# A change to a kernel

A Trainium2 kernel in raw Bass. Each change is traced through the code before it is run; then its result is given, and at the end why.

## The inputs

From the reference program:

~~~python
D_MODEL = 1024
BATCH = 1
SEQ = 512
DEPTH = 1
CTX_LEN = 256
GRID_W = 64
EXPAND = 2
D_INNER = EXPAND * D_MODEL
D_FOURIER = D_INNER // 4
FOURIER_GROUP = 64
N_FOURIER_GROUPS = D_FOURIER // FOURIER_GROUP
D_SSD = D_INNER - D_FOURIER
SSD_HEAD_DIM = 64
N_SSD_HEADS = D_SSD // SSD_HEAD_DIM
N_BC_GROUPS = 4
HEADS_PER_GROUP = N_SSD_HEADS // N_BC_GROUPS
D_STATE = 128
CONV_K = 3
CONV_CH = D_SSD + 2 * N_BC_GROUPS * D_STATE
CHUNK = 128
D_PROJ = 2 * D_FOURIER + D_SSD + CONV_CH + 2 * N_SSD_HEADS
PROJ_SPLITS = (D_FOURIER, 2 * D_FOURIER, 2 * D_FOURIER + D_SSD, 2 * D_FOURIER + D_SSD + CONV_CH)
EPS = 1e-6
DEPTH_2 = 2
HEAD_DIM = 64
HG_HEADS = 4
HG_WIDTH = HG_HEADS * HEAD_DIM
HG_CHUNK = 64
ATT_HEADS = 8
ATT_KV_HEADS = 2
ATT_WIDTH = ATT_HEADS * HEAD_DIM
ATT_KV_WIDTH = ATT_KV_HEADS * HEAD_DIM
WINDOW = 128
ROPE_THETA = 10000.0
SG_GROUPS = 4
SG_WIDTH = SG_GROUPS * HEAD_DIM
SG_CHUNK = 128
MIX_WIDTH = HG_WIDTH + ATT_WIDTH + SG_WIDTH
D_FF = 2816
N_NORMS = 8
def setup_inputs(seed=0):
    out = dict(first_inputs(seed))
    for name, value in second_inputs(seed + 1).items():
        if name != "x":
            out[name + "_2"] = value
    return out
def setup_inputs(seed=0):
    import zlib
    import numpy as np
    out = dict(_drawn_inputs(seed))
    spreads = {}
    factors = {'ctx': 8.0,
     'c_ctx': 8.0,
     'conv_b': 4.689,
     'd_skip': 4.04,
     'ssd_norm_w': 2.971,
     'b_fourier': 24.215,
     'attn_sinks_2': 8.0,
     'sg_ln_gain_2': 3.16,
     'hgrn_norm_gain_2': 3.584}
    for name, (base, spread) in spreads.items():
        noise = np.random.default_rng([zlib.crc32(name.encode()), seed]).standard_normal(out[name].shape)
        drawn = base * np.exp(spread * noise) if base else spread * noise
        out[name] = __import__('jax').numpy.asarray(drawn.astype(out[name].dtype))
    for name, factor in factors.items():
        out[name] = (out[name] * factor).astype(out[name].dtype)
    return out
~~~

## The kernel

This version passes the check below. Parts that the changes do not touch are left out, as marked.

~~~python
from contextlib import ExitStack
import numpy as np
import concourse.bass as bass
from concourse import mybir
F32 = mybir.dt.float32
F32R = mybir.dt.float32r
I32 = mybir.dt.int32
U8 = mybir.dt.uint8
ALU = mybir.AluOpType
ACT = mybir.ActivationFunctionType
AX = mybir.AxisListType
P = 128
SEQ = 512
CTX = 256
D = 1024
# ... lines 16 to 18 left out
UNIT = 8
# ... lines 20 to 28 left out
D_FOUR = 512
D_SSD = 1536
HEADS = 24
GROUPS = 4
GRID_W = 64
ROWS = SEQ // GRID_W
FT4 = D_FOUR // P
# ... lines 36 to 47 left out
    first, tile, block, tiles = {}, {}, 0, 0
    for name, n, k in stages:
        first[name], tile[name] = block, tiles
# ... lines 51 to 56 left out
        self.nc, self.ctx, self.counted = nc, ctx, counted
        self.sems, self.n, self.values, self.freed = {}, {}, {}, {}
# ... lines 59 to 63 left out
    def done(self, name, *keys, bank_of=None):
        s = self.sem(name)
        self.n[name] += 1
        for key in keys:
            assert (name, key) not in self.values, (name, key)
            self.values[name, key] = self.n[name]
        if bank_of is not None:
            self.freed[bank_of] = (name, self.n[name])
        return s, 1
    def after(self, name, key):
        if self.counted is None:
            return self.sem(name), 1
        return self.sem(name), self.counted[0][name, key]
# ... lines 77 to 82 left out
C_ID, C_ONE, C_BLK, C_ROT, C_TRI, C_NEGF, C_NEGB = range(0, 7 * P, P)
# ... lines 84 to 86 left out
C_COLS = C_SEL + 1
def fixed_tables():
    p, f = np.arange(P)[:, None], np.arange(P)[None, :]
    table = np.zeros((P, C_COLS), np.float32)
# ... lines 91 to 107 left out
    part = 2 * np.pi * np.outer(c, c) / 64
# ... lines 109 to 123 left out
def build(nc, a, out, counted, stages, blocks=(1, 2)):
    first_block, first_tile, units = stream_plan(stages)
    ctx = ExitStack()
    with ctx:
        ev = Events(nc, ctx, counted)
        done, after, bank_free = ev.done, ev.after, ev.bank_free
        base = -(-nc.sbuf_base // 32) * 32
        def at(name, offset, shape, dt=F32):
            return nc.alloc_sbuf_tensor_at(name, [P, *shape], dt, offset=base + offset)
        def loads(*names):
            return {n: ctx.enter_context(nc.semaphore(f"loaded_{n}")) for n in names}
        KB = 1024
# ... lines 136 to 142 left out
        CONST = 96 * KB
        DYN = CONST + 15 * KB
        table = at("table", CONST, [C_COLS])
# ... lines 146 to 152 left out
        inv_rms = at("inv_rms", CONST + 11 * KB, [SEQ])
        sq_sum = at("sq_sum", CONST + 13 * KB, [SEQ])
        tmp = [at(f"tmp{i}", DYN + 88 * KB + 2 * KB * i, [SEQ]) for i in range(3)]
# ... lines 156 to 161 left out
        MX = DYN + 39 * KB
# ... lines 163 to 166 left out
        k_dec = at("k_dec", MX + 16 * KB, [2, SEQ])
        hg_att = at("hg_att", MX + 20 * KB, [4, SEQ])
        k_tok = at("k_tok", MX + 28 * KB, [2, 4, P])
        v_tok = at("v_tok", MX + 32 * KB, [2, 4, P])
        state = at("state", MX + 36 * KB, [3, 2, P])
        tot = at("tot", MX + 48 * KB, [2, 4])
# ... lines 173 to 182 stand in the diff
        sg_o = at("sg_o", MX + 10 * KB, [2, SEQ])
        ln_sq = at("ln_sq", MX + 14 * KB, [2, SEQ])
        ctx_raw = at("ctx_raw", DYN + 56 * KB, [KT, CTX])
        ctx_hi = at("ctx_hi", DYN + 40 * KB, [KT, CTX], F32R)
# ... lines 187 to 202 left out
        cum = at("cum", CONST + 7 * KB, [SEQ + CTX])
        dft_c = at("dft_c", CONST + 10 * KB, [2 * P])
        u_in = at("u_in", 80 * KB, [FT4, SEQ])
        h0 = [at("h0_f", 88 * KB, [D_SSD]), at("h0_b", DYN + 64 * KB, [D_SSD])]
        dft_t = at("dft_t", 48 * KB, [2, 4, SEQ])
# ... lines 208 to 213 stand in the diff
        decay = [d[:, 0:4 * SEQ].rearrange("p (i t) -> p i t", t=SEQ) for d in decay_all]
        decay_d = [d[:, :].rearrange("p (i t) -> p i t", t=SEQ + P)[:, :, 0:P] for d in decay_all]
        c_dec = [at(f"c_dec{i}", DYN + (76 - 4 * i) * KB, [2, SEQ]) for i in range(2)]
# ... lines 217 to 230 left out
        ident = table[:, C_ID:C_ID + P]
# ... lines 232 to 234 left out
        banks = ctx.enter_context(nc.psum_tensor("banks", [P, 8, SEQ], F32))
        bank = [banks[:, i] for i in range(8)]
        acc = bank[:4]
        norm_bank = bank[4]
        mix_bank = bank[5:]
        turn_bank = [norm_bank, mix_bank[2]]
# ... lines 241 to 273 left out
        def _(act):
# ... lines 275 to 284 left out
            def tile_ready(stage, m, k):
                last = (first_block[stage] + (m + 1) * k - 1) // UNIT
                high_parts(last + SLOTS)
                act.wait_ge(*after("product", (stage, m)))
            def squares(name, q, k, src, bank_of=None):
# ... lines 290 to 292 left out
                act.activation(dst, src, ACT.Square).then_inc(*done(name, (q, k), bank_of=bank_of))
            def norm_in(q, gain):
                for k in range(KT):
                    act.wait_ge(*after("h_new", (q, k)))
# ... lines 297 to 313 stand in the diff
                act.wait_ge(*after("z", (layer, 3)))
                act.activation(gate_b[:, :, :], z[:, 2:4], ACT.Sigmoid)
                act.activation(key_k[:, :, :], z[:, 2:4], ACT.Sigmoid, scale=-1.0).then_inc(*done("hg_sig", layer))
# ... lines 317 to 324 left out
                act.activation(q_dec[:, :, :], q_dec[:, :, :], ACT.Ln).then_inc(*done("hg_ln", layer))
# ... lines 326 to 334 left out
                act.activation(gate_b[:, :, :], gate_b[:, :, :], ACT.Exp).then_inc(*done("hg_exp", (layer, "end")))
                for g in range(2):
                    act.wait_ge(*after("hg_kt", (layer, g)))
                    act.activation(k_tok[:, g], bank[4 + g][:].rearrange("p (n f) -> p n f", f=P), ACT.Copy)\
                        .then_inc(*done("hg_ktok", (layer, g)))
                for g in range(2):
                    act.wait_ge(*after("hg_o", (layer, g)))
# ... lines 342 to 348 stand in the diff
            def attention(layer):
                act.wait_ge(*after("att_vt", layer))
                act.activation(va_tok[:, :, :], mix_bank[2][:].rearrange("p (n f) -> p n f", f=P), ACT.Copy)\
# ... lines 352 to 358 stand in the diff
                                       accum_out=st[:, 3, e:e + 1])
                    act.activation(st[:, 4], st[:, 2], ACT.Exp).then_inc(*done("att_exp", (layer, i)))
                def turned(i):
                    k0 = 1 if i % 4 == 0 else 0
                    act.wait_ge(*after("att_turned", (layer, i)))
                    act.activation(probs_t[i % 2][:, :, k0:], turn_bank[i % 2][:].rearrange(
                        "p (e k f) -> p e k f", e=2, f=P)[:, :, k0:], ACT.Copy).then_inc(*done("att_pt", (layer, i)))
# ... lines 366 to 375 left out
            def gating(layer):
                act.wait_ge(*after("z", (layer, IN_T - 1)))
# ... lines 378 to 384 stand in the diff
                                   ACT.Copy).then_inc(*done("sg_tok", (layer, g)))
# ... lines 386 to 388 left out
            def first_block_act():
                act.dma_start(h[:, :, :], a["x"].rearrange("p (k t) -> p k t", t=SEQ)).then_inc(ld["h"], 16)
                act.dma_start(par1[:, :], a["par1"]).then_inc(ld["par1"], 16)
                act.dma_start(ctx_raw[:, :, :], a["ctx"].rearrange("p (k t) -> p k t", t=CTX)).then_inc(ld["ctx"], 16)
# ... lines 393 to 397 left out
                act.activation(c_hi[:, :, :], c_silu[:, :, :], ACT.Copy).then_inc(*done("c_high", 0))
                high_parts(SLOTS)
                act.wait_ge(ld["h"], 16)
                act.activation(x_sq[:, :, :], h[:, :, :], ACT.Square).then_inc(*done("x_sq", "x"))
# ... lines 402 to 409 stand in the diff
                    act.wait_ge(*after("in_scaled", (k, 0)))
                    act.activation(xhi[:, k], x_scaled[:, k], ACT.Identity, bias=mod[:, k, 0:1])\
# ... lines 412 to 415 left out
                for m in range(IN1A_T):
                    tile_ready("in1a", m, KT)
                    t = first_tile["in1a"] + m
                    if m == DT0:
                        act.activation(dt_raw[:, 0:SEQ], acc[t % 4][:], ACT.Identity, bias=par1[:, P1_DTB:P1_DTB + 1])\
                            .then_inc(*done("dt_raw", 0, bank_of=t))
                        act.activation(dt_raw[:, SEQ:], ctx_bank[0][:, 0:CTX], ACT.Identity,
                                       bias=par1[:, P1_DTB:P1_DTB + 1]).then_inc(*done("dt_raw", 1))
# ... lines 424 to 447 left out
                for i in range(4):
                    act.wait_ge(*after("four_tok", i))
                    b = 4 + 2 * (i % 2)
                    act.activation(four_tok[:, i].rearrange("p (a j) c f -> p a (j c f)", a=2), banks[:, b:b + 2, :], ACT.Copy)\
                        .then_inc(*done("four_tok_out", i))
                for j in range(FT4):
                    act.wait_ge(*after("four", 3))
# ... lines 455 to 472 stand in the diff
                act.dma_start(h[:, :, :], a["x"].rearrange("p (k t) -> p k t", t=SEQ)).then_inc(ld["x_again"], 16)
                act.dma_start(tmp[0][:].bitcast(I32), a["positions"].broadcast_to([P, SEQ])).then_inc(ld["pos"], 16)
                turn_angles()
                for m in range(KT):
# ... lines 477 to 483 stand in the diff
                act.wait_ge(*after("conv", m))
                if m >= C0:
                    act.activation(c_x[:, n], buf[:, 0:SEQ], ACT.Silu, bias=b).then_inc(*done("conv_out", m))
                elif m < XS0:
                    act.activation(b_x[:, n], buf[:, 0:SEQ], ACT.Silu, bias=b)
                    act.activation(buf[:, SEQ:], buf[:, SEQ:], ACT.Silu, bias=b).then_inc(*done("conv_out", m))
                else:
                    act.activation(buf[:, :], buf[:, :], ACT.Silu, bias=b).then_inc(*done("conv_out", m))
# ... lines 492 to 517 left out
            def head(hd):
                rf, rb = bank[2 * (hd % 2)], bank[2 * (hd % 2) + 1]
                e, dg = decay[hd % 2], diag[hd % 2]
                act.wait_ge(*after("ssd_diag", hd))
                if hd >= 2:
                    act.wait_ge(*after("ssd_y", hd - 2))
                for i in range(4):
                    bf, bb = bias_tok[:, i, hd:hd + 1], bias_tok[:, i, HEADS + hd:HEADS + hd + 1]
                    if i < 3:
                        act.activation(e[:, i, (i + 1) * P:], rf[:, (i + 1) * P:], ACT.Exp, bias=bf)
                    if i:
                        act.activation(e[:, i, 0:i * P], rb[:, 0:i * P], ACT.Exp, bias=bb)
# ... lines 530 to 537 stand in the diff
                    act.activation(tmp[t][:], zs[:, 3 * g + t], ACT.Square).then_inc(*done("ssd_sq", (g, t)))
            eps = small[:, 0:1]
            act.dma_start(table[:, :], a["table"]).then_inc(ld["table"], 16)
            act.dma_start(masks_f[:, :, :], a["masks"].rearrange("p (l f) -> p l f", f=P)).then_inc(ld["masks"], 16)
            act.dma_start(par2[:, :, :], a["par2"].rearrange("l p c -> p l c")).then_inc(ld["par2"], 16)
            if 1 not in blocks:
                act.dma_start(tmp[0][:].bitcast(I32), a["positions"].broadcast_to([P, SEQ])).then_inc(ld["pos"], 16)
                act.dma_start(h[:, :, :], a["x"].rearrange("p (k t) -> p k t", t=SEQ)).then_inc(ld["h"], 16)
            act.wait_ge(*after("prepared", "logits"))
            act.activation(small[:, 8:12], small[:, 8:12], ACT.Exp).then_inc(*done("prepared_act", "logits"))
# ... lines 548 to 555 left out
                high_parts(SLOTS)
            for layer in range(DEPTH):
# ... lines 558 to 564 stand in the diff
                            tile_ready(gu, 2 * j + 1, KT)
                            act.wait_ge(*after("gate_scaled", (q, j)))
                            act.activation(tmp[0][:], tmp[0][:], ACT.Silu).then_inc(*done("silu", (q, j)))
                            act.wait_ge(*after("act_formed", (q, j)))
                            act.activation(act_hi[:, j], tmp[1][:], ACT.Copy).then_inc(*done("act_high", (q, j)))
# ... lines 570 to 578 left out
                    else:
# ... lines 580 to 584 left out
                        for m in range(KT):
                            tile_ready(("gate", layer), m, KT)
                            act.wait_ge(*after("gate2_scaled", (layer, m)))
                            act.activation(y_dyn[:, m], tmp[m % 2][:], ACT.Sigmoid)\
                                .then_inc(*done("gate2", (layer, m)))
                        for m in range(KT):
# ... lines 591 to 603 stand in the diff
                    if k > 1:
                        v.wait_ge(*after("sq_added", (name, q, k - 1)))
                    v.tensor_tensor(sq_sum[:], sq_sum[:], tmp[1 + k % 2][:], ALU.add)\
                        .then_inc(*done("sq_added", (name, q, k)))
# ... lines 608 to 614 stand in the diff
                    if k < KT and q_post == "first":
                        v.scalar_tensor_tensor(h[:, k], h[:, k], gain_post[:, k:k + 1], inv_rms[:],
                                               ALU.mult, ALU.mult).then_inc(*done("h_new", (q_pre, k)))
                    elif k < KT and q_post is not None:
                        if k:
                            v.wait_ge(*after("h_new", (q_pre, k - 1)))
# ... lines 621 to 623 left out
                        v.tensor_tensor(h[:, k], h[:, k], tmp[0][:], ALU.add)\
                            .then_inc(*done("h_new", (q_pre, k)))
                    if k and q_pre != "last":
                        v.wait_ge(*after("x_high", (q_pre, k - 1)))
                        v.scalar_tensor_tensor(xlo[:, k - 1], h[:, k - 1], gain_pre[:, k - 1:k],
# ... lines 629 to 636 stand in the diff
                    .then_inc(*done("mix_low", (layer, t)))
            def hgrn(layer):
                v.memset(hg_att[:, :, :], 0.0)
                v.memset(k_dec[:, :, :], 0.0)
# ... lines 641 to 705 left out
                for g in range(2):
                    v.wait_ge(*after("hg_kv", (layer, g)))
                    for n in range(3):
                        for e in range(2):
# ... lines 710 to 713 left out
                            else:
                                v.wait_ge(*after("hg_state", (layer, g, n - 1, e)))
                                v.scalar_tensor_tensor(state[s, n, g, s], state[s, n - 1, g, s],
# ... lines 717 to 723 stand in the diff
                        .then_inc(*done("hg_normed", (layer, g)))
# ... lines 725 to 729 left out
            def attention(layer):
                for i in range(5):
# ... lines 732 to 735 left out
                    v.tensor_tensor(tmp[0][:], zi, cos_t[:], ALU.mult)
                    v.tensor_tensor(tmp[1][:], acc[i % 4][:], sin_t[:], ALU.mult)\
                        .then_inc(*done("att_rot_terms", (layer, i)))
                    v.wait_ge(*after("att_rot_terms", (layer, i)))
# ... lines 740 to 750 stand in the diff
                    v.wait_ge(*after("att_masked", (layer, i)))
                    v.tensor_reduce(st[:, 0], sc[:, :, w0:], AX.X, ALU.max).then_inc(*done("att_max", (layer, i)))
                    v.wait_ge(*after("att_max", (layer, i)))
                    v.tensor_tensor(st[:, 0], st[:, 0], sink, ALU.max).then_inc(*done("att_max2", (layer, i)))
                    v.wait_ge(*after("att_max2", (layer, i)))
                    v.tensor_scalar(st[:, 1], st[:, 0], -1.0, None, ALU.mult)
# ... lines 757 to 763 stand in the diff
                    v.reciprocal(st[:, 6], st[:, 5]).then_inc(*done("att_rden", (layer, i)))
                    v.wait_ge(*after("att_rden", (layer, i)))
                    v.tensor_tensor(sc[:, :, w0:], sc[:, :, w0:], st[:, 6].unsqueeze(2).broadcast_to([P, 2, 2 * P - w0]),
# ... lines 767 to 774 left out
            def gating(layer):
                v.wait_ge(ld[f"mix{layer}"], 16)
                tri = table[:, C_TRI:C_TRI + P].unsqueeze(1).broadcast_to([P, 4, P])
                v.tensor_tensor(sg_w[:, :, :], mixpar[:, M2_SGW:M2_COLS].rearrange("p (g t) -> p g t", t=P), tri,
                                ALU.mult).then_inc(*done("sg_w", layer))
# ... lines 780 to 786 stand in the diff
                                           ALU.mult, ALU.mult).then_inc(*done("ln_out", (layer, g)))
                for g in range(2):
                    v.wait_ge(*after("sg_mixed", (layer, g)))
                    bias = mixpar[:, M2_SGB + g * P:M2_SGB + (g + 1) * P].unsqueeze(1).broadcast_to([P, 4, P])
# ... lines 791 to 798 left out
            def prepare():
                ready = lambda key: v.wait_ge(*after("prepared", key))
# ... lines 801 to 830 left out
            def prepare_angles():
# ... lines 832 to 843 left out
                for name, dst, turn in (("cos", cos_t, 0.25), ("sin", sin_t, 0.0)):
# ... lines 845 to 851 left out
                    src = tmp[2]
                    for n, c in enumerate((c1, c2, c3)):
# ... lines 854 to 856 left out
                        src = dst
# ... lines 858 to 862 left out
            def first_block_dve():
# ... lines 864 to 871 stand in the diff
                    .then_inc(*done("mod", 0))
                v.wait_ge(*after("mod", 0))
                v.scalar_tensor_tensor(in_scale[:, :, :], mod[:, KT:2 * KT], 1.0,
                                       par1[:, P1_NORM:P1_NORM + KT].unsqueeze(2).broadcast_to([P, KT, 2]),
                                       ALU.add, ALU.mult).then_inc(*done("in_scale", 0))
                v.wait_ge(*after("in_scale", 0))
                v.wait_ge(*after("inverse", "ctx"))
                def lows(k):
                    for c, (src, hi, lo) in enumerate(((x_scaled, xhi, xlo), (ctx_scaled, ctx_hi, ctx_lo))):
                        v.wait_ge(*after("in_high", (k, c)))
                        v.scalar_tensor_tensor(lo[:, k], src[:, k], mod[:, k, c:c + 1], hi[:, k].bitcast(F32),
                                               ALU.add, ALU.subtract).then_inc(*done("in_low", (k, c)))
# ... lines 884 to 894 left out
                for d in range(2):
                    if d:
                        v.wait_ge(*after("state", (0, GROUPS - 1)))
# ... lines 898 to 903 left out
                for j in range(FT4):
                    v.wait_ge(*after("four_high", j))
                    v.tensor_tensor(four_lo[:, j], bank[4 + j], four_hi[:, j].bitcast(F32), ALU.subtract)\
                        .then_inc(*done("four_low", j))
                for m in range(FT4):
                    t = first_tile["four"] + m
# ... lines 910 to 924 stand in the diff
                    v.wait_ge(*after("mix1_high", t))
                    v.tensor_tensor(mix1_lo(t), mix1(t), mix1_hi(t).bitcast(F32), ALU.subtract)\
# ... lines 927 to 938 left out
            def convolve(m):
# ... lines 940 to 945 left out
                src = acc[t % 4][:].rearrange("p (y x) -> p y x", x=GRID_W)
                dst = buf[:, 0:SEQ].rearrange("p (y x) -> p y x", x=GRID_W)
                v.tensor_scalar(dst, src, w[:, 4:5], None, ALU.mult).then_inc(*done("conv_tap", (m, 4)))
                last = 4
# ... lines 950 to 1005 left out
            def masked_diagonals(hd):
                v.wait_ge(*after("ssd_rows", hd))
                for d, neg in enumerate((C_NEGF, C_NEGB)):
                    ins = v.tensor_tensor(diag[hd % 2][:, d], bank[2 * (hd % 2) + d].rearrange("p (i f) -> p i f", f=P),
                                          table[:, neg:neg + P].unsqueeze(1).broadcast_to([P, 4, P]), ALU.add)
                ins.then_inc(*done("ssd_diag", hd))
            def head(hd):
                e, ed, dg = decay[hd % 2], decay_d[hd % 2], diag[hd % 2]
                v.wait_ge(*after("ssd_exp", hd))
                v.tensor_tensor(ed, ed, dg[:, 1], ALU.add).then_inc(*done("ssd_sum", hd))
                v.wait_ge(*after("ssd_sum", hd))
                if hd % 6 == 0:
                    v.wait_ge(*after("cbt", (hd // 6, 3)))
                v.tensor_tensor(e[:, :, :], e[:, :, :], cbt[:, :, :], ALU.mult).then_inc(*done("ssd_cb", hd))
                v.wait_ge(*after("ssd_cb", hd))
                v.scalar_tensor_tensor(ed, ident.unsqueeze(1).broadcast_to([P, 4, P]), par1[:, P1_D + hd:P1_D + hd + 1],
                                       ed, ALU.mult, ALU.add).then_inc(*done("ssd_m", hd))
                v.wait_ge(*after("ssd_row_exp", hd))
                cd = c_dec[hd % 2][:, :, :]
                v.tensor_tensor(cd, cd, c_x[:, hd // 6].unsqueeze(1).broadcast_to([P, 2, SEQ]), ALU.mult)\
                    .then_inc(*done("ssd_c", hd))
            def gate_tile(t):
# ... lines 1028 to 1034 stand in the diff
                                           ALU.mult, ALU.mult).then_inc(*done("mix1", FT4 + t))
            prepare()
# ... lines 1037 to 1111 left out
        def _(pe):
# ... lines 1113 to 1148 left out
            def hgrn(layer):
# ... lines 1150 to 1179 left out
                for g in range(2):
                    pe.wait_ge(*after("hg_state", (layer, g, 2, 1)))
                    for n in range(4):
# ... lines 1183 to 1186 left out
                        for e in range(2):
                            s = slice(64 * e, 64 * e + 64)
                            mm = pe.matmul(acc[2 + g][s, cs], v_tok[:, g, n, s], hg_att[:, 2 * g + e, cs],
# ... lines 1190 to 1193 left out
            def attention(layer):
# ... lines 1195 to 1200 left out
                def score(i):
                    t, n = divmod(i, 4)
                    if i == 0:
                        pe.wait_ge(*after("att_roped", (layer, 4)))
                    if i >= 2:
                        pe.wait_ge(*after("att_masked", (layer, i - 2)))
                    w0 = P if n == 0 else 0
                    for e in range(2):
                        s = slice(64 * e, 64 * e + 64)
                        mm = pe.matmul(acc[2 * (i % 2) + e][:, w0:2 * P], z[s, 8 + t, n * P:(n + 1) * P],
                                       z[s, 12, (n - 1) * P + w0:(n + 1) * P], start=True, stop=True)
                    mm.then_inc(*done("att_scores", (layer, i)))
                def turn_probs(i):
                    pe.wait_ge(*after("att_probs", (layer, i)))
                    if i >= 2:
                        pe.wait_ge(*after("att_pt", (layer, i - 2)))
# ... lines 1217 to 1223 stand in the diff
                    pe.wait_ge(*after("att_pt", (layer, i)))
                    if n == 0 and t >= 2:
                        pe.wait_ge(*after("mix_low", (layer, 2 + t - 2)))
                    k0 = 1 if n == 0 else 0
                    for e in range(2):
                        s = slice(64 * e, 64 * e + 64)
                        for k in range(k0, 2):
                            mm = pe.matmul(mix_bank[t % 2][s, n * P:(n + 1) * P], va_tok[:, n - 1 + k, s],
# ... lines 1232 to 1244 stand in the diff
                for g in range(2):
                    mm = pe.matmul(mix_bank[0][:], ones, z[:, 16 + g], start=(g == 0), stop=(g == 1))
                mm.then_inc(*done("ln_mean", layer))
                sum_features((layer, "ln"), after("ln_sq", layer), mix_bank[1][:], [ln_sq[:, 0], ln_sq[:, 1]])
# ... lines 1249 to 1253 left out
                for g in range(2):
                    for n in range(4):
                        for e in range(2):
                            s, f = slice(64 * e, 64 * e + 64), (2 * g + e) * 64
                            mm = pe.matmul(mix_bank[2 * g][s, n * P:(n + 1) * P], sg_tok[:, n, f:f + 64], sg_w[:, 2 * g + e],
                                           start=True, stop=True)
                    mm.then_inc(*done("sg_mixed", (layer, g)))
            def first_block_pe():
# ... lines 1262 to 1264 left out
                for m in range(ADA_T):
# ... lines 1266 to 1268 left out
                    for k in range(KT):
# ... lines 1270 to 1272 left out
                        mm = pe.matmul(dst, w_l, c_hi[:, k], start=False, stop=(k == KT - 1))
# ... lines 1274 to 1286 left out
            def in_tile(stage, m, with_ctx):
                t, u = first_tile[stage] + m, first_block[stage] // UNIT + m
                dst, cdst = acc[t % 4][:], ctx_bank[m % 2][:, 0:CTX]
                if counted and t - 4 >= ADA_T:
                    pe.wait_ge(*bank_free(t - 4))
# ... lines 1292 to 1298 stand in the diff
                        pe.wait_ge(*after("in_low", (k, 1)))
                    w_h, w_l = whi[:, u % SLOTS, k], wlo[:, u % SLOTS, k]
                    first, last = k == 0, k == KT - 1
                    pe.matmul(dst, w_h, xhi[:, k], start=first, stop=False)
# ... lines 1303 to 1307 left out
                    mm = pe.matmul(dst, w_l, xhi[:, k], start=False, stop=last)
                mm.then_inc(*done("product", ("unit", u), (stage, m)))
            def turn_conv(m):
# ... lines 1311 to 1316 left out
                for i in range(2):
                    mm = pe.transpose(mix_bank[2][:, i * P:(i + 1) * P], buf[:, SEQ + i * P:SEQ + (i + 1) * P], ident)
                mm.then_inc(*done("conv_turned", m))
            def states():
# ... lines 1321 to 1323 left out
                for i in range(2):
                    mm = pe.transpose(bank[5][:, i * P:(i + 1) * P], dt[1][:, SEQ + i * P:SEQ + (i + 1) * P], ident)
                mm.then_inc(*done("dt_turned", 0))
                for d in range(2):
                    pe.wait_ge(*after("ctx_weighted", d))
                    for g in range(GROUPS):
                        if d:
                            pe.wait_ge(*after("h0", (0, g)))
                        for i in range(2):
                            mm = pe.matmul(bank[4 + g][:, 0:384], ctx_b_tok[:, i, g * P:(g + 1) * P],
                                           ctx_weighted[:, i, g * 384:(g + 1) * 384], start=(i == 0), stop=(i == 1))
                        mm.then_inc(*done("state", (d, g)))
            def fourier():
                pe.wait_ge(ld["dft_c"], 16)
                pe.wait_ge(*after("h0", (1, GROUPS - 1)))
                for i in range(4):
                    if i >= 2:
                        pe.wait_ge(*after("four_tok_out", i - 2))
                    for j in range(FT4):
                        mm = pe.matmul(bank[4 + 2 * (i % 2) + j // 2][:, (j % 2) * 2 * P:(j % 2 + 1) * 2 * P],
                                       u_in[:, j, i * P:(i + 1) * P], dft_c[:, :], start=True, stop=True)
                    mm.then_inc(*done("four_tok", i))
                pe.wait_ge(*after("four_tok_out", 3))
                pe.wait_ge(ld["dft_t"], 16)
                for j in range(FT4):
                    for n in range(8):
                        c, i = n % 2, n // 2
                        mm = pe.matmul(bank[4 + j], four_tok[:, i, j, c], dft_t[:, c, i], start=(n == 0), stop=(n == 7))
                    mm.then_inc(*done("four", j))
            def ssd():
                def rows(hd):
# ... lines 1355 to 1365 stand in the diff
                        if i >= 2:
                            pe.wait_ge(*after("cbt", (g, i - 2)))
                        elif i == 0 and g:
                            pe.wait_ge(*after("ssd_cb", 6 * g - 1))
                        pe.matmul(bank[6 + i % 2], b_x[:, g, i * P:(i + 1) * P], c_x[:, g], start=True, stop=True)\
                            .then_inc(*done("cb", (g, i)))
                def y(hd):
# ... lines 1373 to 1380 left out
                    for d in range(2):
                        mm = pe.matmul(dst, h0[d][:, s], c_dec[hd % 2][:, d], start=False, stop=(d == 1))
                    mm.then_inc(*done("ssd_y", hd))
                def group_sum(g):
                    sum_features(("ssd", g), after("ssd_sq", (g, 2)), bank[6], [tmp[t][:] for t in range(3)])
# ... lines 1386 to 1394 stand in the diff
                    if hd % 6 == 5 and hd + 1 < HEADS:
                        cb((hd + 1) // 6)
                group_sum(GROUPS - 1)
            pe.wait_ge(ld["table"], 16)
# ... lines 1399 to 1419 left out
def blocks_of(w, rows=None):
# ... lines 1421 to 1505 left out
~~~

## The check

Each version is built for the chip and then run in the instruction-level simulator with its race detector on. The run must end, and the outputs must be finite and agree with the reference within bounds. A version can fail by a data race, a semaphore race, a deadlock, NaN or inf, wrong values, a read of memory that it has not written, or a refusal by the build. The simulator fills memory that was never written with NaN and refuses most reads of bytes that still belong to an earlier tile. The race detector takes semaphore waits and drains, with what follows from them, as order. Queue order serves between TensorE's matmuls and transposes, except in the row-tile case below; on another engine it does not order a compute instruction's write after an earlier compute instruction's read, whatever the distance. It also counts as data races, when nothing orders them, two engines on one PSUM bank and 32-partition quadrant, reads included; two matmuls from different row tiles of one tiling mode into one bank and quadrant; and two Pool instructions in which different Q7 cores both read or both write the same 16 partitions, the cores being counted from each operand's start partition. A wait on an engine's compute instruction covers its earlier compute instructions. Most reads of SBUF or PSUM bytes last written under another tensor's name are refused, padding included.

## Change 1, to the kernel above

~~~diff
--- before.py
+++ after.py
@@ -173,10 +173,10 @@
         e_tot = at("e_tot", MX + 48 * KB + 32, [2, 4])
         hg_o = at("hg_o", MX + 40 * KB, [2, SEQ])
         va_tok = at("va_tok", MX, [4, P])
-        scores = [at(f"scores{i}", MX + 2 * KB * (1 + i), [2, 2 * P]) for i in range(2)]
+        scores = [at(f"scores{i}", MX + 2 * KB * (8 + i), [2, 2 * P]) for i in range(3)]
         probs_t = [at(f"probs_t{i}", MX + 2 * KB * (3 + i), [2, 2, P]) for i in range(2)]
         att_o = [at(f"att_o{i}", MX + 2 * KB * (5 + i), [SEQ]) for i in range(2)]
-        stat = [at(f"stat{i}", MX + 14 * KB + 64 * i, [7, 2]) for i in range(2)]
+        stat = [at(f"stat{i}", MX + 14 * KB + 64 * i, [7, 2]) for i in range(3)]
         ln_x = at("ln_x", MX, [2, SEQ])
         sg_tok = at("sg_tok", MX + 4 * KB, [4, 2 * P])
         sg_w = at("sg_w", MX + 8 * KB, [4, P])
@@ -208,6 +208,9 @@
         four_tok = at("four_tok", 64 * KB, [4, FT4, 2, P])
         four_hi = at("four_hi", 80 * KB, [FT4, SEQ], F32R)
         four_lo = at("four_lo", DYN + 71 * KB, [FT4, SEQ], F32R)
+        cum_hi = at("cum_hi", 80 * KB, [SEQ], F32R)
+        cum_lo = at("cum_lo", 82 * KB, [SEQ], F32R)
+        ident_r = at("ident_r", 84 * KB, [P], F32R)
         cbt = at("cbt", 48 * KB, [4, SEQ])
         diag = [at(f"diag{i}", (56 + 4 * i) * KB, [2, 4, P]) for i in range(2)]
         decay_all = [at(f"decay{i}", (64 + 8 * i) * KB, [4 * (SEQ + P)]) for i in range(2)]
@@ -297,17 +300,20 @@
                     act.activation(xhi[:, k], h[:, k], ACT.Copy, scale=gain[:, k:k + 1])\
                         .then_inc(*done("x_high", (q, k)))
                     squares("h_sq", q, k, h[:, k])
-            def root(key, n, src=None, dst=None):
+            def inverse_root(key, n, src=None, dst=None):
+                dst = inv_rms[:] if dst is None else dst
                 act.wait_ge(*after("summed", key))
-                act.activation(inv_rms[:] if dst is None else dst, norm_bank[:] if src is None else src,
-                               ACT.Sqrt, scale=1.0 / n, bias=eps).then_inc(*done("root", key))
+                act.activation(dst, norm_bank[:] if src is None else src, ACT.Ln, scale=1.0 / n, bias=eps)\
+                    .then_inc(*done("log", key))
+                act.wait_ge(*after("log", key))
+                act.activation(dst, dst, ACT.Exp, scale=-0.5).then_inc(*done("inverse", key))
             def y_out(stage, q, k, y):
                 for m in range(KT):
                     tile_ready(stage, m, k)
                     t = first_tile[stage] + m
                     act.activation(y[:, m], acc[t % 4][:], ACT.Copy).then_inc(*done("y_copied", (q, m)))
                     squares("y_sq", q, m, acc[t % 4][:], bank_of=t)
-                root(("post", q), D)
+                inverse_root(("post", q), D)
             def mix_high(layer, t, src):
                 act.activation(xhi[:, t], src, ACT.Copy).then_inc(*done("mix_high", (layer, t)))
             def hgrn(layer):
@@ -342,7 +348,7 @@
                     act.activation(hg_o[:, g], acc[2 + g][:], ACT.Copy).then_inc(*done("hg_o_copied", (layer, g)))
                     act.activation(diff[:, g], acc[2 + g][:], ACT.Square).then_inc(*done("hg_o_sq", (layer, g)))
                 for g in range(2):
-                    root((layer, "hg", g), 64, mix_bank[g][:], k_dec[:, g])
+                    inverse_root((layer, "hg", g), 64, mix_bank[g][:], k_dec[:, g])
                 for g in range(2):
                     act.wait_ge(*after("mix_out", (layer, g)))
                     mix_high(layer, g, hg_o[:, g])
@@ -352,7 +358,7 @@
                     .then_inc(*done("att_vtok", layer))
                 def exps(i):
                     w0 = P if i % 4 == 0 else 0
-                    st, sc = stat[i % 2], scores[i % 2]
+                    st, sc = stat[i % 3], scores[i % 3]
                     act.wait_ge(*after("att_shift", (layer, i)))
                     for e in range(2):
                         act.activation(sc[:, e, w0:], sc[:, e, w0:], ACT.Exp, bias=st[:, 1, e:e + 1],
@@ -378,7 +384,7 @@
                 act.activation(z[:, 14:18], z[:, 14:18], ACT.Gelu_apprx_tanh).then_inc(*done("gelu", layer))
                 act.wait_ge(*after("ln_x", layer))
                 act.activation(ln_sq[:, :, :], ln_x[:, :, :], ACT.Square).then_inc(*done("ln_sq", layer))
-                root((layer, "ln"), 2 * P, mix_bank[1][:], tmp[0][:])
+                inverse_root((layer, "ln"), 2 * P, mix_bank[1][:], tmp[0][:])
                 for g in range(2):
                     act.wait_ge(*after("sg_vt", (layer, g)))
                     act.activation(sg_tok[:, :, g * P:(g + 1) * P], acc[g][:].rearrange("p (n f) -> p n f", f=P),
@@ -402,8 +408,8 @@
                 act.wait_ge(ld["ctx"], 16)
                 act.activation(ctx_sq[:, :, :], ctx_raw[:, :, :], ACT.Square).then_inc(*done("x_sq", "ctx"))
                 act.wait_ge(*after("eps", 0))
-                root("x", D)
-                root("ctx", D, mix_bank[0][:, 0:CTX], sq_sum[:, 0:CTX])
+                inverse_root("x", D)
+                inverse_root("ctx", D, mix_bank[0][:, 0:CTX], sq_sum[:, 0:CTX])
                 for m in range(ADA_T):
                     tile_ready("ada", m, KT)
                 for k in range(KT):
@@ -455,18 +461,21 @@
                     act.activation(four_hi[:, j], bank[4 + j], ACT.Copy).then_inc(*done("four_high", j))
                 for m in range(FT4):
                     tile_ready("four", m, FT4)
+                act.activation(cum_hi[:], cum[:, 0:SEQ], ACT.Copy)
+                act.activation(ident_r[:], ident, ACT.Copy).then_inc(*done("cum_high", 0))
                 for g in range(GROUPS):
-                    for i in range(4):
-                        act.wait_ge(*after("cb", (g, i)))
-                        act.activation(cbt[:, i], bank[6 + i % 2], ACT.Copy).then_inc(*done("cbt", (g, i)))
                     for hd in range(6 * g, 6 * g + 6):
                         head(hd)
+                        if hd % 6 == 0:
+                            for i in range(4):
+                                act.wait_ge(*after("cb", (g, i)))
+                                act.activation(cbt[:, i], bank[6 + i % 2], ACT.Copy).then_inc(*done("cbt", (g, i)))
                         if hd % 6 == 1 and g:
                             group_squares(g - 1)
                         if hd % 6 == 2 and g:
-                            root(("ssd", g - 1), 3 * P, bank[6], inv_rms[:])
+                            inverse_root(("ssd", g - 1), 3 * P, bank[6], inv_rms[:])
                 group_squares(GROUPS - 1)
-                root(("ssd", GROUPS - 1), 3 * P, bank[6], inv_rms[:])
+                inverse_root(("ssd", GROUPS - 1), 3 * P, bank[6], inv_rms[:])
                 for t in range(MIX_T):
                     act.wait_ge(*after("mix1", MIX_T - 1))
                     act.activation(mix1_hi(t), mix1(t), ACT.Copy).then_inc(*done("mix1_high", t))
@@ -477,7 +486,7 @@
                     tile_ready("out1", m, MIX_T)
                     act.wait_ge(*after("residual", m))
                     squares("res_sq", "first", m, h[:, m])
-                root("first", D)
+                inverse_root("first", D)
             def conv_out(m):
                 n = m - B0 if m < XS0 else m - XS0 if m < C0 else m - C0
                 buf, b = conv[m % 2], par1[:, P1_CB + m - B0:P1_CB + m - B0 + 1]
@@ -530,8 +539,8 @@
                     act.activation(e[:, i, i * P:(i + 1) * P], dg[:, 0, i], ACT.Exp, bias=bf)
                     ins = act.activation(dg[:, 1, i], dg[:, 1, i], ACT.Exp, bias=bb)
                 ins.then_inc(*done("ssd_exp", hd))
-                act.activation(c_dec[hd % 2][:, 0], rf, ACT.Exp)
-                act.activation(c_dec[hd % 2][:, 1], rb, ACT.Exp).then_inc(*done("ssd_row_exp", hd))
+                act.activation(c_dec[hd % 2][:, :, :], banks[:, 2 * (hd % 2):2 * (hd % 2) + 2], ACT.Exp)\
+                    .then_inc(*done("ssd_row_exp", hd))
             def group_squares(g):
                 for t in range(3):
                     act.wait_ge(*after("ssd_gated", 3 * g + t))
@@ -558,7 +567,7 @@
                 for s in range(4):
                     q = (layer, s)
                     norm_in(q, par2[:, layer, P2_NORM + 16 * s:P2_NORM + 16 * s + KT])
-                    root(("pre", q), D)
+                    inverse_root(("pre", q), D)
                     if s in (0, 2):
                         gu = ("gu", layer, s // 2)
                         for j in range(FT):
@@ -591,13 +600,10 @@
                             tile_ready(("proj", layer), m, PLE_T)
                             act.wait_ge(*after("y_formed", (q, m)))
                             squares("y_sq", q, m, y_dyn[:, m])
-                        root(("post", q), D)
+                        inverse_root(("post", q), D)
             high_parts(units)
         @block.vector
         def _(v):
-            def inverse(key, dst):
-                v.wait_ge(*after("root", key))
-                v.reciprocal(dst, dst).then_inc(*done("inverse", key))
             def sq_add(name, q, k):
                 v.wait_ge(*after(name, (q, k)))
                 if k:
@@ -608,7 +614,6 @@
             def boundary(q_post, y, q_pre, gain_post, gain_pre):
                 if q_post is not None:
                     post = q_post if q_post == "first" else ("post", q_post)
-                    inverse(post, inv_rms[:])
                 for k in range(KT + 1):
                     if k == 0 and q_post is not None:
                         v.wait_ge(*after("inverse", post))
@@ -629,8 +634,6 @@
                                                xhi[:, k - 1].bitcast(F32), ALU.mult, ALU.subtract)\
                             .then_inc(*done("x_low", (q_pre, k - 1)))
                         sq_add("h_sq", q_pre, k - 1)
-                if q_pre != "last":
-                    inverse(("pre", q_pre), inv_rms[:])
             def mix_low(layer, t, src):
                 v.wait_ge(*after("mix_high", (layer, t)))
                 v.tensor_tensor(xlo[:, t], src, xhi[:, t].bitcast(F32), ALU.subtract)\
@@ -717,7 +720,6 @@
                                                        e_tot[s, g, n:n + 1], kv, ALU.mult, ALU.add)\
                                     .then_inc(*done("hg_state", (layer, g, n, e)))
                 for g in range(2):
-                    inverse((layer, "hg", g), k_dec[:, g])
                     v.wait_ge(*after("inverse", (layer, "hg", g)))
                     v.wait_ge(*after("hg_o_copied", (layer, g)))
                     v.tensor_tensor(hg_o[:, g], hg_o[:, g], k_dec[:, g], ALU.mult)\
@@ -740,11 +742,11 @@
                     v.tensor_tensor(zi, tmp[0][:], tmp[1][:], ALU.add).then_inc(*done("att_roped", (layer, i)))
                 def shifts(i):
                     t, w0 = i // 4, P if i % 4 == 0 else 0
-                    st, sc = stat[i % 2], scores[i % 2]
+                    st, sc = stat[i % 3], scores[i % 3]
                     sink = par2[:, layer, P2_SINK + 2 * t:P2_SINK + 2 * t + 2]
                     v.wait_ge(*after("att_scores", (layer, i)))
-                    if i >= 2:
-                        v.wait_ge(*after("att_turned", (layer, i - 2)))
+                    if i >= 3:
+                        v.wait_ge(*after("att_turned", (layer, i - 3)))
                     mask = table[:, C_AMASK + w0:C_AMASK + 2 * P].unsqueeze(1).broadcast_to([P, 2, 2 * P - w0])
                     v.scalar_tensor_tensor(sc[:, :, w0:], banks[:, 2 * (i % 2):2 * (i % 2) + 2, w0:2 * P],
                                            SCALE, mask, ALU.mult, ALU.add).then_inc(*done("att_masked", (layer, i)))
@@ -757,7 +759,7 @@
                     v.tensor_tensor(st[:, 2], sink, st[:, 0], ALU.subtract).then_inc(*done("att_shift", (layer, i)))
                 def probabilities(i):
                     w0 = P if i % 4 == 0 else 0
-                    st, sc = stat[i % 2], scores[i % 2]
+                    st, sc = stat[i % 3], scores[i % 3]
                     v.wait_ge(*after("att_exp", (layer, i)))
                     v.tensor_tensor(st[:, 5], st[:, 3], st[:, 4], ALU.add).then_inc(*done("att_den", (layer, i)))
                     v.wait_ge(*after("att_den", (layer, i)))
@@ -780,7 +782,6 @@
                 v.wait_ge(*after("ln_mean", layer))
                 v.scalar_tensor_tensor(ln_x[:, :, :], mix_bank[0][:].unsqueeze(1).broadcast_to([P, 2, SEQ]), -1.0 / (2 * P),
                                        z[:, 16:18], ALU.mult, ALU.add).then_inc(*done("ln_x", layer))
-                inverse((layer, "ln"), tmp[0][:])
                 v.wait_ge(*after("inverse", (layer, "ln")))
                 for g in range(2):
                     v.scalar_tensor_tensor(ln_x[:, g], ln_x[:, g], par2[:, layer, P2_LN + g:P2_LN + g + 1], tmp[0][:],
@@ -864,8 +865,6 @@
                 v.wait_ge(*after("c_high", 0))
                 v.tensor_tensor(c_lo[:, :, :], c_silu[:, :, :], c_hi[:, :, :].bitcast(F32), ALU.subtract)\
                     .then_inc(*done("c_low", 0))
-                inverse("x", inv_rms[:])
-                inverse("ctx", sq_sum[:, 0:CTX])
                 v.wait_ge(*after("product", ("ada", ADA_T - 1)))
                 v.tensor_tensor(mod[:, :, :], bank[7][:, 0:2 * ADA_T].rearrange("p (m c) -> p m c", c=2),
                                 par1[:, P1_ADA:P1_ADA + ADA_T].unsqueeze(2).broadcast_to([P, ADA_T, 2]), ALU.add)\
@@ -910,15 +909,19 @@
                     v.wait_ge(*after("product", ("four", m)))
                     v.scalar_tensor_tensor(zf[:, m], acc[t % 4][:], par1[:, P1_BF + m:P1_BF + m + 1], zf[:, m],
                                            ALU.add, ALU.mult).then_inc(*done("mix1", m, bank_of=t))
-                for hd in range(HEADS + 1):
-                    if hd < HEADS:
-                        masked_diagonals(hd)
-                    if hd:
-                        head(hd - 1)
-                        if (hd - 1) % 2 and hd > 2:
-                            gate_tile((hd - 1) // 2 - 1)
-                        if (hd - 1) % 6 == 3 and hd > 6:
-                            group_norm((hd - 1) // 6 - 1)
+                v.wait_ge(*after("cum_high", 0))
+                v.tensor_tensor(cum_lo[:], cum[:, 0:SEQ], cum_hi[:].bitcast(F32), ALU.subtract)\
+                    .then_inc(*done("cum_low", 0))
+                masked_diagonals(0)
+                masked_diagonals(1)
+                for hd in range(HEADS):
+                    head(hd)
+                    if hd + 2 < HEADS:
+                        masked_diagonals(hd + 2)
+                    if hd % 2 and hd > 1:
+                        gate_tile(hd // 2 - 1)
+                    if hd % 6 == 3 and hd > 6:
+                        group_norm(hd // 6 - 1)
                 gate_tile(ST - 1)
                 group_norm(GROUPS - 1)
                 for t in range(MIX_T):
@@ -1028,7 +1031,6 @@
                 v.wait_ge(*after("ssd_y", 2 * t + 1))
                 v.tensor_tensor(zs[:, t], zs[:, t], bank[4 + t % 2], ALU.mult).then_inc(*done("ssd_gated", t))
             def group_norm(g):
-                inverse(("ssd", g), inv_rms[:])
                 v.wait_ge(*after("inverse", ("ssd", g)))
                 for t in range(3 * g, 3 * g + 3):
                     v.scalar_tensor_tensor(zs[:, t], zs[:, t], par1[:, P1_SSD + t:P1_SSD + t + 1], inv_rms[:],
@@ -1217,7 +1219,7 @@
                     for e in range(2):
                         for k in range(1 if i % 4 == 0 else 0, 2):
                             c = (2 * e + k) * P
-                            mm = pe.transpose(turn_bank[i % 2][:, c:c + P], scores[i % 2][:, e, k * P:(k + 1) * P], ident)
+                            mm = pe.transpose(turn_bank[i % 2][:, c:c + P], scores[i % 3][:, e, k * P:(k + 1) * P], ident)
                     mm.then_inc(*done("att_turned", (layer, i)))
                 def values(i):
                     t, n = divmod(i, 4)
@@ -1232,13 +1234,15 @@
                                            probs_t[i % 2][:, e, k], start=(k == k0), stop=(k == 1))
                     mm.then_inc(*done("att_o", (layer, "part", i), *([(layer, t)] if n == 3 else [])))
                 pe.wait_ge(*after("att_vtok", layer))
-                for i in range(16 + 2):
+                score(0)
+                score(1)
+                for i in range(16 + 1):
+                    if i + 2 < 16:
+                        score(i + 2)
                     if i < 16:
-                        score(i)
-                    if 1 <= i <= 16:
-                        turn_probs(i - 1)
-                    if i >= 2:
-                        values(i - 2)
+                        turn_probs(i)
+                    if i:
+                        values(i - 1)
             def gating(layer):
                 pe.wait_ge(*after("gelu", layer))
                 pe.wait_ge(*after("mix_low", (layer, 5)))
@@ -1292,7 +1296,7 @@
                 if with_ctx and m >= 2:
                     pe.wait_ge(*(after("dt_raw", 1) if m == 2 else after("conv", m - 2)))
                 elif with_ctx and m == 0:
-                    pe.wait_ge(*after("root", "ctx"))
+                    pe.wait_ge(*after("inverse", "ctx"))
                 pe.wait_ge(unit_split, u + 1)
                 for k in range(KT):
                     if m == 0 and stage == "in1a":
@@ -1355,11 +1359,12 @@
                     if hd >= 2:
                         pe.wait_ge(*after("ssd_row_exp", hd - 2))
                     elif hd == 0:
-                        pe.wait_ge(*after("mix1", FT4 - 1))
+                        pe.wait_ge(*after("cum_low", 0))
                     for d in range(2):
-                        r = C_ID + d * HEADS + hd
-                        mm = pe.matmul(bank[2 * (hd % 2) + d], table[:, r:r + 1].broadcast_to([P, P]), cum[:, 0:SEQ],
-                                       start=True, stop=True)
+                        r = d * HEADS + hd
+                        one_row = ident_r[:, r:r + 1].broadcast_to([P, P])
+                        for n, part in enumerate((cum_hi, cum_lo)):
+                            mm = pe.matmul(bank[2 * (hd % 2) + d], one_row, part[:], start=(n == 0), stop=(n == 1))
                     mm.then_inc(*done("ssd_rows", hd))
                 def cb(g):
                     for i in range(4):
@@ -1386,9 +1391,10 @@
                 pe.wait_ge(*after("four_low", 3))
                 cb(0)
                 rows(0)
+                rows(1)
                 for hd in range(HEADS):
-                    if hd + 1 < HEADS:
-                        rows(hd + 1)
+                    if hd + 2 < HEADS:
+                        rows(hd + 2)
                     if hd % 6 == 2 and hd > 6:
                         group_sum(hd // 6 - 1)
                     y(hd)
~~~

### Trace

1. The hunks in order, without judgement.
   - Allocation: `scores` goes from two buffers at MX+2 KB to three at MX+16, 18 and 20 KB. `stat` goes from two to three.
   - Allocation: new `cum_hi` (80 KB), `cum_lo` (82 KB) and `ident_r` (84 KB), all F32R.
   - ACT: `root` becomes `inverse_root`, an Ln, a wait on "log", then an Exp that increments "inverse". Callers in y_out, hgrn, gating, block 1, ssd, the layers and "first" follow.
   - ACT attention uses `stat[i % 3]`, `scores[i % 3]`.
   - ACT ssd: adds writes of `cum_hi` and `ident_r` ("cum_high"). The four `cbt` copies of a group move from before the group's heads to after the first one, `head(6g)`.
   - ACT `head`: one Exp over two banks replaces two for `c_dec`.
   - DVE: `inverse` and its calls are removed.
   - DVE: attention indices go mod 3, with the wait on `att_turned` i-3.
   - DVE ssd: `cum_low` is added. The head loop now runs `masked_diagonals` two ahead.
   - PE: `turn_probs` reads `scores[i % 3]`. The attention loop issues `score` two ahead.
   - PE: `in_tile` waits on ("inverse", "ctx"). `rows` becomes two F32R matmuls for each `d`. `ssd` issues `rows` two ahead.

2. Scores placement. Each buffer is 2·256·4 = 2 KB, so the three fill MX+16 to MX+22 KB, over `k_dec` (16–20) and the start of `hg_att` (20–28). Is `k_dec` still being read when scores[0] is written? The reader is DVE's `hg_o *= k_dec`. The writer is DVE's `att_masked` 0, which waits on `att_scores` 0. That waits on PE for `att_roped` 4, a DVE increment issued after hgrn's work, so the read is covered. `hg_att` is read by PE before `hg_o`, and DVE waited on "hg_o_copied", which follows it. Later `ln_sq` (14–18 KB) overlaps scores[0] and `stat`. ACT writes it after `ln_x`, which waits on `ln_mean`, issued on PE after the wait on `mix_low` 5, the last attention tile.

3. Scores contents and rotation. For i=0, w0=128, so columns 128–255 of both halves are written, and PE transposes k=1 only. i=1 and i=2 write buffers 1 and 2 in full. i=3 reuses buffer 0 after `att_turned` 0. i=4 has w0=128 and uses buffer 1, again reading only that part. i=15 uses buffer 0. `stat` takes 3·64 = 192 bytes from MX+14 KB, clear of the scores.

4. Attention order on PE. score 0, score 1, then per trip score(i+2), turn_probs(i), values(i-1). score(2) waits on `att_masked` 0, which DVE gives from scores 0 alone. At i=7, score 9 waits on `att_masked` 7 and score 7 was issued two trips earlier. At i=16 only values(15) remains. The DVE and ACT drivers (lines 366–375 and 767–774) are left out, so their order is not judged. DVE's new wait on i-3 is weaker, which matches three buffers.

5. `inverse_root`. Ln(x/n + eps), then Exp with scale -0.5, gives 1/sqrt(x/n + eps). The Exp reads what the Ln wrote on the same engine, and `act.wait_ge(*after("log", key))` orders it. "inverse" now has one incrementing engine, ACT. With `inverse` go its waits on "root". Consumers shown keep waits on "inverse": boundary, hg, ln, `group_norm`, and ("inverse", "ctx") in block 1, which also covers the earlier "x". Consumers of ("pre", q) are left out. The write of `inv_rms` sits behind "summed", as the Sqrt's did. PE's wait on ("inverse", "ctx") covers the Ln's read of the bank.

6. New F32R tensors. `cum_hi`, `cum_lo` and `ident_r` lie over `four_hi` (80–88 KB), which PE reads in the "four" products. ACT passes `tile_ready("four", m, FT4)` for all m before writing, so those reads are over. `cum_lo` waits on "cum_high", and rows(0) waits on "cum_low". That chain covers both ACT writes, since `ident_r` carries the increment. High and low parts accumulate with start on n=0 and stop on n=1 in one bank.

7. Two-bank Exp. `banks[:, 2*(hd%2):...+2]` is [P, 2, 512] into `c_dec` [P, 2, 512], so shapes agree. The `four_tok` copy likewise reads two banks in one ACT instruction.

8. Moved `cbt` copies, middle group. For g=1, PE issues cb(1) after y(5). i=0 and i=1 go to banks 6 and 7, and i=2 waits on `cbt` (1,0). ACT gives that after head(6). head(6) needs `ssd_diag` 6, which needs `ssd_rows` 6. PE issued rows(6) in trip hd=4, before cb(1). head(6) also waits on `ssd_y` 4, from the same trip. So group 1 proceeds. Bank 6 is also used by group_sum(0) at trip 8; it waits on `ssd_sq` (0,2), which follows the copies on ACT.

9. Moved `cbt` copies, first group. Does PE have rows(0) issued before it needs `cbt`? PE's order is:
   - `pe.wait_ge(*after("four_low", 3))`, then `cb(0)`, `rows(0)`, `rows(1)`.
   - Inside cb(0): i=0 writes bank 6 and i=1 writes bank 7. At i=2, `pe.wait_ge(*after("cbt", (g, i - 2)))` waits on `cbt` (0,0).
   
   ACT's order for g=0, hd=0 is `head(hd)` first, then the copies that give `cbt` (0,0). head(0) opens with `act.wait_ge(*after("ssd_diag", hd))`. "ssd_diag" 0 comes from DVE's masked_diagonals(0), which opens with `v.wait_ge(*after("ssd_rows", hd))`. "ssd_rows" 0 is incremented only by the last matmul of rows(0), which stands after cb(0) on PE.

10. Can anything break that ring? Each key is given once (`assert (name, key) not in self.values`), so no other instruction can be recorded as `ssd_rows` 0 or `cbt` (0,0). A semaphore count could not run ahead either: later increments of "cbt" come from the same stalled ACT queue, and later increments of "ssd_rows" from the same stalled PE queue. The Trainium skill's overview page says that each engine has its own instruction stream and program counter and meets the others only through semaphores, so PE cannot pass its wait to reach rows(0). In the old order ACT's copies stood before head(0), so cb(0) could finish first. The ring is PE at cb(0) i=2, ACT at head(0), DVE at masked_diagonals(0).

11. Rest of the DVE loop, briefly. head(hd), then masked_diagonals(hd+2), whose rows wait on `ssd_row_exp` hd. In steady state ACT gives that before head(hd+2), so no second ring shows. `diag[hd % 2]` is rewritten after head(hd)'s `ssd_m`, whose PE and ACT predecessors are behind `ssd_rows` and `ssd_exp`.

12. Weighing. No earlier race, illegal operand or stale read follows from the printed lines for block 1 up to the Fourier product. The ring of step 9 is met on every schedule, at the first head of the SSD part of block 1. The forecast is that PE, ACT and DVE stop for ever there, and nothing later is reached.

Verdict before the run: it deadlocks (chance of passing: 3 in 100).

### Result

The version deadlocked.

~~~text
DeadlockException: Deadlock detected!
simulate(): machine quiescent with 58 timeline(s) still parked — deadlock:
  core 0 I-20392: parked on SemWait { wait: SyncWait { sync_type: semaphore, id: 104, ant_name: Some("unit_split"), wait_mode: sem_ge_reg, wait_value: None, wait_reg: Some("SP_tmp_189") }, receive_overhead_ns: 0 }
  core 0 I-232: parked on SemWait { wait: SyncWait { sync_type: semaphore, id: 121, ant_name: Some("unit_high"), wait_mode: sem_ge_reg, wait_value: None, wait_reg: Some("Pool_tmp_229") }, receive_overhead_ns: 35 }
  core 0 I-4376: parked on SemWait { wait: SyncWait { sync_type: semaphore, id: 217, ant_name: Some("ssd_rows"), wait_mode: sem_ge_imm, wait_value: Some(1), wait_reg: None }, receive_overhead_ns: 7 }
  core 0 I-733: parked on SemWait { wait: SyncWait { sync_type: semaphore, id: 154, ant_name: Some("ssd_diag"), wait_mode: sem_ge_imm, wait_value: Some(1), wait_reg: None }, receive_overhead_ns: 8 }
[cut]
~~~

## Trying a fix

Step 9 found this ring. The printed part of the message shows two sides: I-4376 parked on `ssd_rows` at 1 is DVE's masked_diagonals(0), and I-733 parked on `ssd_diag` at 1 is ACT's head(0). The cut hides PE's wait on `cbt` (0,0).

~~~diff
--- before.py
+++ after.py
@@ -1390,7 +1390,7 @@
                     sum_features(("ssd", g), after("ssd_sq", (g, 2)), bank[6], [tmp[t][:] for t in range(3)])
                 pe.wait_ge(*after("four_low", 3))
-                cb(0)
                 rows(0)
                 rows(1)
+                cb(0)
                 for hd in range(HEADS):
                     if hd + 2 < HEADS:
~~~

With rows(0) and rows(1) first, DVE can give `ssd_diag` 0, ACT can finish head(0) and copy `cbt`, and cb(0) can go on. The rows need only `cum_low` 0 and banks 0 to 3; cb(0) keeps its `four_low` wait for banks 6 and 7. Later groups already issue their rows before cb. The risk is a hidden fault in the F32R product with a broadcast operand, the attention rotation or the Ln and Exp roots. Chance of passing: 85 in 100.

The patched version passed the check.

The pass confirms that with `rows(0)` and `rows(1)` ahead of `cb(0)` the ring is gone, and that the simulator found no second fault; the patched version was not run on a chip. The patch cures the fault and keeps every part of the change. It gives up only the early place of group 0's first products on PE. Moving group 0's copies back ahead of head(0) on ACT would also open the ring. No hunk was tested alone.

## Why change 1 failed

The rule is in the code: each queue passes its waits in order, and PE's third `cb` product needs an ACT copy that, after the change, needs PE's later `rows`. In the kernel before the change, ACT copied `cbt` ahead of head(0), so `cb(0)` could finish before `rows(0)`. A chip would hang too, since the engines have their own streams and meet only through semaphores.

The trace in hindsight. The forecast of a deadlock was right. Steps 9 and 10 decided it: step 9 compared the order on three engines for the first group, and step 10 ruled out any other source for the two counts.

Step 8's claim that group 1 proceeds is borne out, because the patched version keeps that order and moves only `cb(0)`. The pass also settles for the checker the doubts in steps 2 to 7 and 11 about the third score buffer, the missing `root` waits, the overlay on `four_hi` and the two-bank Exp. It covers as well what was left unjudged: the ACT and DVE attention drivers in step 4 and the ("pre", q) consumers in step 5.

To carry over. When one engine's evacuation of a PSUM bank is moved behind other work, list what that work waits on, directly or through other engines, and check that whatever part of it comes from the engine that waits for the evacuation is issued before that wait; check the prologue separately, since a middle trip can be sound while the first is not.
